# Convolution start: zero borders of the padded input and the opening tap of the two vector-engine chunks moved to other engines

A Trainium2 kernel in raw Bass, reviewed for correctness before it was run.

## The reference

~~~python
import math
import jax, jax.numpy as jnp
from jax import lax
import numpy as np
D_MODEL = 1024
BATCH = 1
SEQ = 256
DEPTH = 2
ATTN_HEADS = 8
HEAD_DIM = 64
ATTN_WIDTH = ATTN_HEADS * HEAD_DIM
CONV_GROUPS = 8
CONV_WIDTH = D_MODEL - ATTN_WIDTH
CONV_KERNEL = 31
MIX_IN = 3 * ATTN_WIDTH + 2 * CONV_WIDTH
ROPE_THETA = 10000.0
MOBA_BLOCK = 256
MOBA_TOPK = 3
MOBA_Q_CHUNK = 32
PEER_HEADS = 8
PEER_NKEYS = 128
PEER_EXPERTS = PEER_NKEYS * PEER_NKEYS
PEER_QDIM = 256
PEER_HALF = PEER_QDIM // 2
PEER_TOPK = 16
PEER_TOK_CHUNK = 128
DEEPNORM_ALPHA = (2 * DEPTH) ** 0.25
DEEPNORM_BETA = (8 * DEPTH) ** -0.25
LN_EPS = 1e-5
kernel_name = "hymba_moba_conformer_peer_deepnorm"
def layer_norm(x, g, b):
    xf = x.astype(jnp.float32)
    mu = jnp.mean(xf, axis=-1, keepdims=True)
    xc = xf - mu
    var = jnp.mean(xc * xc, axis=-1, keepdims=True)
    y = xc * lax.rsqrt(var + LN_EPS) * g.astype(jnp.float32) + b.astype(jnp.float32)
    return y.astype(x.dtype)
def rope_tables(S):
    pos = jnp.arange(S, dtype=jnp.float32)
    inv = jnp.power(ROPE_THETA, -jnp.arange(0, HEAD_DIM, 2, dtype=jnp.float32) / HEAD_DIM)
    ang = pos[:, None] * inv[None, :]
    return jnp.cos(ang), jnp.sin(ang)
def apply_rope(t, cos, sin):
    tf = t.astype(jnp.float32)
    half = HEAD_DIM // 2
    t1, t2 = tf[..., :half], tf[..., half:]
    out = jnp.concatenate([t1 * cos - t2 * sin, t2 * cos + t1 * sin], axis=-1)
    return out.astype(t.dtype)
def split_heads(t, B, S):
    return t.reshape(B, S, ATTN_HEADS, HEAD_DIM).transpose(0, 2, 1, 3)
def moba_attention(q, k, v):
    B, H, S, Dh = q.shape
    nb = -(-S // MOBA_BLOCK)
    sp = nb * MOBA_BLOCK
    pad = ((0, 0), (0, 0), (0, sp - S), (0, 0))
    kb = jnp.pad(k, pad).reshape(B, H, nb, MOBA_BLOCK, Dh)
    vb = jnp.pad(v, pad).reshape(B, H, nb, MOBA_BLOCK, Dh)
    k_mean = jnp.mean(kb.astype(jnp.float32), axis=3)
    gate = jnp.einsum('bhsd,bhnd->bhsn', q.astype(jnp.float32), k_mean)
    q_blk = jnp.arange(S) // MOBA_BLOCK
    fully_past = jnp.arange(nb)[None, :] < q_blk[:, None]
    gate = jnp.where(fully_past, gate, -jnp.inf)
    n_sel = max(1, min(MOBA_TOPK, nb - 1))
    sel_score, sel_idx = lax.top_k(gate, n_sel)
    sel_valid = jnp.isfinite(sel_score)
    nc = S // MOBA_Q_CHUNK
    scale = HEAD_DIM ** -0.5
    b_ix = jnp.arange(B)[:, None, None, None]
    h_ix = jnp.arange(H)[None, :, None, None]
    def to_chunks(a):
        a = a.reshape(B, H, nc, MOBA_Q_CHUNK, *a.shape[3:])
        return jnp.moveaxis(a, 2, 0)
    def chunk_fn(args):
        q_c, idx_c, valid_c, start = args
        k_sel = kb[b_ix, h_ix, idx_c]
        v_sel = vb[b_ix, h_ix, idx_c]
        own = start // MOBA_BLOCK
        k_own = lax.dynamic_index_in_dim(kb, own, axis=2, keepdims=False)
        v_own = lax.dynamic_index_in_dim(vb, own, axis=2, keepdims=False)
        s_sel = jnp.einsum('bhqd,bhqrpd->bhqrp', q_c, k_sel,
                           preferred_element_type=jnp.float32) * scale
        s_sel = jnp.where(valid_c[..., None], s_sel, -jnp.inf)
        s_sel = s_sel.reshape(B, H, MOBA_Q_CHUNK, n_sel * MOBA_BLOCK)
        q_pos = start + jnp.arange(MOBA_Q_CHUNK)
        k_pos = own * MOBA_BLOCK + jnp.arange(MOBA_BLOCK)
        s_own = jnp.einsum('bhqd,bhpd->bhqp', q_c, k_own,
                           preferred_element_type=jnp.float32) * scale
        s_own = jnp.where(k_pos[None, :] <= q_pos[:, None], s_own, -jnp.inf)
        p = jax.nn.softmax(jnp.concatenate([s_sel, s_own], axis=-1), axis=-1).astype(v.dtype)
        p_sel = p[..., :n_sel * MOBA_BLOCK].reshape(B, H, MOBA_Q_CHUNK, n_sel, MOBA_BLOCK)
        p_own = p[..., n_sel * MOBA_BLOCK:]
        return (jnp.einsum('bhqrp,bhqrpd->bhqd', p_sel, v_sel)
                + jnp.einsum('bhqp,bhpd->bhqd', p_own, v_own))
    starts = jnp.arange(nc, dtype=jnp.int32) * MOBA_Q_CHUNK
    out = lax.map(chunk_fn, (to_chunks(q), to_chunks(sel_idx), to_chunks(sel_valid), starts))
    return jnp.moveaxis(out, 0, 2).reshape(B, H, S, Dh)
def conformer_conv(a, gate, w, b, g, beta):
    u = a * jax.nn.sigmoid(gate)
    u = lax.conv_general_dilated(u, w[:, None, :], window_strides=(1,),
                                 padding=[(CONV_KERNEL - 1, 0)],
                                 dimension_numbers=('NWC', 'WIO', 'NWC'),
                                 feature_group_count=CONV_WIDTH) + b
    return jax.nn.silu(layer_norm(u, g, beta))
def peer_ffn(x, w_q, sub_keys, u_tab, v_tab):
    B, S, D = x.shape
    q = (x @ w_q).reshape(B, S, PEER_HEADS, 2, PEER_HALF)
    s = jnp.einsum('bshcd,hckd->bshck', q, sub_keys, preferred_element_type=jnp.float32)
    top_s, top_i = lax.top_k(s, PEER_TOPK)
    comb = top_s[..., 0, :, None] + top_s[..., 1, None, :]
    comb = comb.reshape(B, S, PEER_HEADS, PEER_TOPK * PEER_TOPK)
    best_s, best_c = lax.top_k(comb, PEER_TOPK)
    i1 = jnp.take_along_axis(top_i[..., 0, :], best_c // PEER_TOPK, axis=-1)
    i2 = jnp.take_along_axis(top_i[..., 1, :], best_c % PEER_TOPK, axis=-1)
    expert = (i1 * PEER_NKEYS + i2).reshape(B, S, PEER_HEADS * PEER_TOPK)
    gates = jax.nn.softmax(best_s, axis=-1).reshape(B, S, PEER_HEADS * PEER_TOPK).astype(x.dtype)
    nc = S // PEER_TOK_CHUNK
    def to_chunks(a):
        a = a.reshape(B, nc, PEER_TOK_CHUNK, *a.shape[2:])
        return jnp.moveaxis(a, 1, 0)
    def chunk_fn(args):
        x_c, e_c, g_c = args
        u = u_tab[e_c]
        h = jax.nn.gelu(jnp.einsum('bcd,bced->bce', x_c, u), approximate=False)
        return jnp.einsum('bce,bced->bcd', g_c * h, v_tab[e_c])
    y = lax.map(chunk_fn, (to_chunks(x), to_chunks(expert), to_chunks(gates)))
    return jnp.moveaxis(y, 0, 1).reshape(B, S, D)
def setup_inputs(seed: int = 0) -> dict:
    key = jax.random.key(seed)
    ks = jax.random.split(key, 16)
    f32 = jnp.float32
    x = jax.random.normal(ks[0], (BATCH, SEQ, D_MODEL), f32)
    col_scale = jnp.concatenate([
        jnp.ones((2 * ATTN_WIDTH,), f32),
        jnp.full((ATTN_WIDTH,), DEEPNORM_BETA, f32),
        jnp.ones((2 * CONV_WIDTH,), f32)])
    w_in = jax.random.normal(ks[1], (DEPTH, D_MODEL, MIX_IN), f32) * D_MODEL ** -0.5 * col_scale
    conv_w = jax.random.normal(ks[2], (DEPTH, CONV_KERNEL, CONV_WIDTH), f32) * CONV_KERNEL ** -0.5
    conv_b = 0.01 * jax.random.normal(ks[3], (DEPTH, CONV_WIDTH), f32)
    conv_ln_g = 1.0 + 0.01 * jax.random.normal(ks[4], (DEPTH, CONV_WIDTH), f32)
    conv_ln_b = 0.01 * jax.random.normal(ks[5], (DEPTH, CONV_WIDTH), f32)
    w_out = jax.random.normal(ks[6], (DEPTH, D_MODEL, D_MODEL), f32) * D_MODEL ** -0.5 * DEEPNORM_BETA
    ln1_g = 1.0 + 0.01 * jax.random.normal(ks[7], (DEPTH, D_MODEL), f32)
    ln1_b = 0.01 * jax.random.normal(ks[8], (DEPTH, D_MODEL), f32)
    peer_wq = jax.random.normal(ks[9], (DEPTH, D_MODEL, PEER_HEADS * PEER_QDIM), f32) * D_MODEL ** -0.5
    peer_keys = jax.random.normal(ks[10], (DEPTH, PEER_HEADS, 2, PEER_NKEYS, PEER_HALF), f32) * PEER_HALF ** -0.5
    peer_u = jax.random.normal(ks[11], (DEPTH, PEER_EXPERTS, D_MODEL), f32) * D_MODEL ** -0.5
    peer_v = jax.random.normal(ks[12], (DEPTH, PEER_EXPERTS, D_MODEL), f32) * DEEPNORM_BETA
    ln2_g = 1.0 + 0.01 * jax.random.normal(ks[13], (DEPTH, D_MODEL), f32)
    ln2_b = 0.01 * jax.random.normal(ks[14], (DEPTH, D_MODEL), f32)
    return {"x": x, "w_in": w_in, "conv_w": conv_w, "conv_b": conv_b,
            "conv_ln_g": conv_ln_g, "conv_ln_b": conv_ln_b, "w_out": w_out,
            "ln1_g": ln1_g, "ln1_b": ln1_b, "peer_wq": peer_wq, "peer_keys": peer_keys,
            "peer_u": peer_u, "peer_v": peer_v, "ln2_g": ln2_g, "ln2_b": ln2_b}
def reference(x, w_in, conv_w, conv_b, conv_ln_g, conv_ln_b, w_out, ln1_g, ln1_b,
              peer_wq, peer_keys, peer_u, peer_v, ln2_g, ln2_b):
    B, S, _ = x.shape
    cos, sin = rope_tables(S)
    cuts = [ATTN_WIDTH, 2 * ATTN_WIDTH, 3 * ATTN_WIDTH, 3 * ATTN_WIDTH + CONV_WIDTH]
    for l in range(DEPTH):
        proj = x @ w_in[l]
        q, k, v, a, g = jnp.split(proj, cuts, axis=-1)
        q = apply_rope(split_heads(q, B, S), cos, sin)
        k = apply_rope(split_heads(k, B, S), cos, sin)
        attn = moba_attention(q, k, split_heads(v, B, S))
        attn = attn.transpose(0, 2, 1, 3).reshape(B, S, ATTN_WIDTH)
        conv = conformer_conv(a, g, conv_w[l], conv_b[l], conv_ln_g[l], conv_ln_b[l])
        mixed = jnp.concatenate([attn, conv], axis=-1) @ w_out[l]
        x = layer_norm(DEEPNORM_ALPHA * x + mixed, ln1_g[l], ln1_b[l])
        ffn = peer_ffn(x, peer_wq[l], peer_keys[l], peer_u[l], peer_v[l])
        x = layer_norm(DEEPNORM_ALPHA * x + ffn, ln2_g[l], ln2_b[l])
    return x
_drawn_inputs = setup_inputs
def setup_inputs(seed=0):
    import zlib
    import numpy as np
    out = dict(_drawn_inputs(seed))
    spreads = {}
    factors = {'conv_b': 2.841, 'conv_ln_g': 3.419, 'conv_ln_b': 3.476}
    for name, (base, spread) in spreads.items():
        noise = np.random.default_rng([zlib.crc32(name.encode()), seed]).standard_normal(out[name].shape)
        drawn = base * np.exp(spread * noise) if base else spread * noise
        out[name] = __import__('jax').numpy.asarray(drawn.astype(out[name].dtype))
    for name, factor in factors.items():
        out[name] = (out[name] * factor).astype(out[name].dtype)
    return out
~~~

## The kernel before

This version passed the check below.

Parts that the change does not touch are left out, as marked.

~~~python
from contextlib import ExitStack
import numpy as np
import concourse.bass as bass
from concourse import mybir
P = 128
SEQ, D, DEPTH = 256, 1024, 2
HEADS, DH = 8, 64
AW = HEADS * DH
CW = D - AW
TAPS = 31
PH, NK, TOPK = 8, 128, 16
HC = 2 * PH
ALPHA = (2 * DEPTH) ** 0.25
EPS = 1e-5
SCALE = DH ** -0.5
MASKED = -1e30
LOWEST = -3e38
TT = SEQ // P
KC = D // P
CT = CW // P
PAIRS = HEADS // 2
HALF = D // 2
AG0 = 0
QKV0 = AG0 + 2 * CT
WO0 = QKV0 + 3 * (KC // 2)
WQ0 = WO0 + KC
U0 = WQ0 + HC
V0 = U0 + NK
TILES = V0 + NK
RING = 4
HALF_TILES = U0 + NK - WQ0
UNITS = HALF_TILES // 2
RAW_RING, UNIT_SLOTS, UNIT_SEMS = 8, 8, 4
EARLY = 4
QP_BANKS = 3
BOUND_UNIT = 2.0 ** -26
LEAST = 2.0 ** -100
EXPONENT = 0x7F800000
LN_REACH = float(D) ** 0.5
HI_LEAD, LO_LEAD = 3, 2
WHI_LEAD, WLO_LEAD = 2, 1
GROUP = 8
GROUPS = SEQ // GROUP
GROUP_TILES = NK // 2 // GROUPS
TURN_GROUPS = RING // GROUP_TILES
TABLE_BLOCKS = 6
SHIFTS, SHIFTED = 4, 3
STRIP = P // SHIFTS
WINDOW = 288
TAP_STEPS = (2, 8, 8)
assert SHIFTS * TAP_STEPS[-1] == TAPS + 1
PE_SHARE = SHIFTS * TAP_STEPS[0]
REACH = [SHIFTS * (steps - 1) + SEQ for steps in TAP_STEPS]
assert max(REACH) + SHIFTS - 1 <= WINDOW
PER_CHUNK = TAPS + 3
TOTALS = CW // STRIP
DVE_TAPS = ((0, 0, 4, 3, 4, 4, 4, 3), (4, 4, 4, 4, 2, 6, 4, 4))
assert sum(map(sum, DVE_TAPS)) == 2 * TAPS - PE_SHARE
PROBS_RING = 4
TURNS = NK // RING
LAST = TURNS - 1
TOP_GROUPS = 4
SUM_BEHIND = 4
AT_START, AT_NORM = (20, 4), (0, 44)
AHEAD_CLOCK, AT_NORM_AHEAD = (5, 22), (0, 0)
KEEP_X = 5
CONV_BEHIND = 5
SCORE_GROUPS = HC // TOP_GROUPS
PAIR_HEADS = 2
EXP_TURN, CHOSEN_TURN = 11, 13
G_TURN = TURNS // 2
A_RESTS = ((0, 1, 1, 1), (1, 1, 1, 0)) + ((1, 1, 1, 1), (1, 1, 1, 0)) * 3
B_RESTS = ((1, 1, 1, 1),) * 4
C_RESTS = (0, 1, 0, 1, 0, 1, 0, 1) * 2
MATCH_SUMS = 4
V_TILES = NK // 2
V_GROUPS = V_TILES // RING
V_TURN = TURNS - V_GROUPS
V_RAW_GROUPS, V_SLOTS = 3, 4
V_RAW = V_RAW_GROUPS * RING
V_AHEAD = 2
X_ADDED_AT = (5, 6)
PARTS = 2
GATE_UNIT = 2.0 ** 15
SEG = NK // 2
WIDE, NARROW = 4, 4
WIDE_SUMS = WIDE * TOPK
SUMS = WIDE_SUMS + (TOPK - WIDE) * NARROW
assert (WIDE + 1) * (NARROW + 1) > TOPK
DVE_STEPS = 431
class Signal:
    def __init__(self, ctx, nc, name, per_layer, unit=1, primed=0):
        self.sem = ctx.enter_context(nc.semaphore(name))
        self.per_layer, self.unit, self.primed = per_layer, unit, primed
        self.one = (self.sem, unit)
    def __call__(self, layer, k):
        return self.sem, (layer * self.per_layer + k + self.primed) * self.unit
class Steps:
    def __init__(self, engine, sem, base, per_turn):
        self.engine, self.sem, self.per_turn = engine, sem, per_turn
        self.base, self.n = base, 0
    def __call__(self, instruction):
        instruction.then_inc(self.sem, 1)
        self.n += 1
        return self.n
    def settle(self, n=None):
        self.engine.wait_ge(self.sem, self.base + (self.n if n is None else n))
    def settle_alone(self, held):
        self.settle()
        self.engine.sem_inc(held, 1)
    def turn(self, i, per_turn):
        return Steps(self.engine, self.sem, self.base + self.n + i * per_turn, per_turn)
    def ended(self, turn, turns=1):
        assert turn.n == turn.per_turn, (turn.n, turn.per_turn)
        self.n += turns * turn.n
def build(nc, x_in, stream, keys_t, conv_p, ln_p, rope, causal, x1_dram, out):
    f32, f32r, u32, bf16, f16 = (mybir.dt.float32, mybir.dt.float32r, mybir.dt.uint32,
                                 mybir.dt.bfloat16, mybir.dt.float16)
    ALU, ACT = mybir.AluOpType, mybir.ActivationFunctionType
    X = mybir.AxisListType.X
    ds = bass.ds
    ctx = ExitStack()
    with ctx:
# ... lines 124 to 248 left out
        bank = [ctx.enter_context(nc.psum_tensor(f"bank{n}", [P, 512], f32)) for n in range(8)]
# ... lines 250 to 269 left out
        unit_in = [signal(f"unit_in{s}", 2 * len(range(s, UNITS - EARLY // 2, UNIT_SEMS)), 16)
                   for s in range(UNIT_SEMS)]
        early_in = [signal(f"early_raw_in{q}", 2, 16) for q in range(EARLY // 2)]
        squared, summed_ps = signal("unit_squared", UNITS), signal("unit_sum_ps", UNITS)
        bound_made = signal("unit_bound_made", UNITS)
        unit_made, back_made = signal("unit_made", UNITS), signal("unit_back_made", UNITS)
        sums_made = signal("bound_sums_made", 1)
        peaks_found, x_unit = signal("x_peaks_found", 2), signal("x_unit_made", 5)
        x_power = signal("x_power_made", 1)
        hi_done = signal("hi_done", TILES)
        lo_done = [signal(f"lo_done{j}", TILES // RING) for j in range(RING)]
        tile_used = signal("tile_used", TILES, primed=RING)
        x_loaded = [signal(f"x_loaded{t}", 1, 16) for t in range(TT)]
        consts_made = signal("consts_made", 1)
        pool_setup = signal("pool_setup", 1)
        x_ready = signal("x_ready", 2 * TT, primed=2 * TT)
        first_summed = signal("first_tokens_summed", 2)
        half_summed = signal("second_tokens_half_summed", 2)
        rope_in, ln1_in = signal("rope_in", 1, 16), signal("ln1_params_in", 2, 16)
        conv_in = signal("conv_params_in", 1, 16)
        keys_in = signal("keys_in", 1, 16)
        ln2_in = signal("ln2_params_in", 2, 16)
        xt_ps, xt_hi, xt_lo = signal("xt_ps", 8), signal("xt_hi", 8), signal("xt_lo", 8)
        sig_done, conv_u = signal("sigmoid_done", CT), signal("conv_u", CT)
        rotated, v_done = signal("rotated", 2 * TT), signal("v_done", TT)
        qk_ps, qk_done = signal("qk_t_ps", 4), signal("qk_t_done", 4)
        sc_ps = signal("scores_ps", HEADS)
        masks_made, eps_made = signal("masks_made", 3), signal("eps_made", 1)
        max_done, exp_done = signal("max_done", HEADS), signal("exp_done", 2 * HEADS)
        pr_done, pt_ps = signal("probs_done", HEADS), signal("probs_t_ps", HEADS)
        pt_done, pv_ps = signal("probs_t_done", HEADS), signal("pv_ps", PAIRS)
        mix_hi, mix_lo = signal("mixed_hi", PAIRS), signal("mixed_lo", PAIRS)
        mix_conv_hi, mix_conv = signal("mixed_conv_hi", CT), signal("mixed_conv", CT)
        acc_done, mean_ps = signal("conv_done", 1), signal("conv_mean_ps", 1)
        centred, sq_done = signal("conv_centred_done", 1), signal("conv_squares_done", 1)
        sums_ps, sums_out = signal("chunk_sums_ps", 2), signal("chunk_sums_out", 2)
        var_ps, var_done = signal("conv_var_ps", 1), signal("conv_var_done", 1)
        std_done, normed = signal("conv_std_done", 1), signal("conv_normed", CT)
        silu_done = signal("silu_done", CT)
        ln_meaned, ln_squared = signal("ln_mean", 2 * TT), signal("ln_squares", 2 * TT)
        ln_root = signal("ln_root", 2 * TT)
        x1_ready = signal("x1_ready", 2 * TT)
        x1_kept, x1_back = signal("x1_in_dram", TT, 16), signal("x1_back", TT, 16)
        u_kept = [signal(f"u_in_dram{n}", 1, 16) for n in range(SHIFTED)]
        shifted_in = [signal(f"shifted_u_in{n}", SHIFTS, 16) for n in range(SHIFTED)]
        four_taps_in = signal("four_taps_in", SHIFTS, 16)
        strips_summed = signal("strip_sums", SHIFTS - 1)
        spread_made, conv_ps = signal("spread_taps_made", SHIFTED), signal("conv_ps", SHIFTED)
        conv_out = signal("conv_ps_out", 2)
# ... lines 319 to 329 left out
        act_held = ctx.enter_context(nc.semaphore("act_held"))
        pe_held = ctx.enter_context(nc.semaphore("pe_held"))
        dve_held = ctx.enter_context(nc.semaphore("dve_held"))
        pool_held = ctx.enter_context(nc.semaphore("pool_held"))
        dve_steps = ctx.enter_context(nc.semaphore("dve_steps"))
# ... lines 335 to 364 left out
        def _(sp):
# ... lines 366 to 376 left out
            for layer in range(DEPTH):
                first = layer * turns
                if layer:
                    sp.wait_ge(*tile_used(layer - 1, TILES))
                sp.dma_start(conv_sb[:, :, :], conv_p[ds(layer * P, P), :]).then_inc(*conv_in.one)
                for s in range(SHIFTS):
                    column = (CT - SHIFTED) * PER_CHUNK + s
# ... lines 384 to 403 left out
                for f in range(EARLY, HALF_TILES):
# ... lines 405 to 408 left out
                    elif f < EARLY + RAW_RING:
                        sp.wait_ge(*tile_used(layer, n - 3 * RING + 1))
                    else:
                        before = n - RAW_RING
# ... lines 413 to 445 left out
            sp.wait_ge(*out_done(0, 2 * TT))
        @block.gpsimd
        def _(pool):
            nc.gpsimd.iota(iota[:, :], pattern=[[1, P]], base=0, channel_multiplier=0,
                           allow_small_or_imprecise_dtypes=True)
            nc.gpsimd.memset(ones[:, :], 1.0 / CW)
            nc.gpsimd.memset(tri_f[:, :], 0.0)
            nc.gpsimd.memset(ident[:, :], 0.0).then_inc(*pool_setup.one)
            pool.wait_ge(*pool_setup(0, 1))
            nc.gpsimd.affine_select(out=tri_f[:, :], in_=tri_f[:, :], compare_op=ALU.is_ge,
                                    fill=MASKED, base=0, pattern=[[-1, P]], channel_multiplier=1)
            nc.gpsimd.affine_select(out=ident[:, :], in_=ident[:, :], compare_op=ALU.not_equal,
                                    fill=1.0, base=0, pattern=[[-1, P]], channel_multiplier=1)\
              .then_inc(*consts_made.one)
            def diagonal(s):
                return ident[:, s * STRIP:(s + 1) * STRIP]
            pool.wait_ge(*consts_made(0, 1))
            nc.gpsimd.tensor_tensor(strip_sum[:, :], diagonal(0), diagonal(1), ALU.add)\
              .then_inc(*strips_summed.one)
            pool.wait_ge(*strips_summed(0, 1))
            nc.gpsimd.tensor_tensor(strip_part[:, :], strip_sum[:, :], diagonal(2), ALU.add)\
              .then_inc(*strips_summed.one)
            pool.wait_ge(*strips_summed(0, 2))
            nc.gpsimd.tensor_tensor(strip_sum[:, :], strip_part[:, :], diagonal(3), ALU.add)\
              .then_inc(*strips_summed.one)
            for layer in range(DEPTH):
                def unit_to_half(q):
                    slot = slice(q % UNIT_SLOTS, q % UNIT_SLOTS + 1)
                    pool.wait_ge(*bound_made(layer, q + 1))
                    nc.gpsimd.tensor_scalar(whole_number(to_half[:, slot]),
                                            whole_number(bound[:, slot]), -1.0, float(191 << 23),
                                            ALU.mult, ALU.add).then_inc(*unit_made.one)
                unit_to_half(0)
                pool.wait_ge(*peaks_found(layer, 2))
                nc.gpsimd.tensor_scalar(w_unit[:, 0:1], x_peak[:, 0:1], x_peak[:, 1:2], LEAST,
                                        ALU.add, ALU.max).then_inc(*w_made.one)
                nc.gpsimd.tensor_scalar(x_peak[:, 2:3], x_peak[:, 0:1], LN_REACH, x_peak[:, 1:2],
                                        ALU.mult, ALU.add).then_inc(*x_unit.one)
                pool.wait_ge(*x_unit(layer, 1))
                nc.gpsimd.tensor_scalar(x_peak[:, 3:4], x_peak[:, 2:3], LEAST, None, ALU.max)\
                  .then_inc(*x_unit.one)
                pool.wait_ge(*x_power(layer, 1))
                nc.gpsimd.tensor_scalar(whole_number(x_peak[:, 5:6]), whole_number(x_peak[:, 4:5]),
                                        -1.0, float(268 << 23), ALU.mult, ALU.add)\
                  .then_inc(*x_unit.one)
                nc.gpsimd.tensor_scalar(x_peak[:, 6:7], x_peak[:, 4:5], 2.0 ** -15, None,
                                        ALU.mult).then_inc(*x_unit.one)
                pool.wait_ge(*x_unit(layer, 4))
                nc.gpsimd.tensor_scalar(x_peak[:, 7:8], whole_number(x_peak[:, 6:7]),
                                        float(-63 << 23), None, ALU.add).then_inc(*x_unit.one)
                pool.wait_ge(*x_unit(layer, 5))
                for q in range(UNITS):
                    if q:
                        unit_to_half(q)
                    slot = slice(q % UNIT_SLOTS, q % UNIT_SLOTS + 1)
                    nc.gpsimd.tensor_scalar(whole_number(from_half[:, slot]),
                                            whole_number(bound[:, slot]), x_peak[:, 7:8], None,
                                            ALU.add).then_inc(*back_made.one)
                pool.wait_ge(*reach_made(layer, 1))
                nc.gpsimd.tensor_scalar(w_unit[:, 3:4], whole_number(w_unit[:, 1:2]), -1.0,
                                        float(309 << 23), ALU.mult, ALU.add).then_inc(*w_made.one)
                pool.wait_ge(*u_top(layer, 1))
                pool.wait_ge(*w_made(layer, 2))
                nc.gpsimd.tensor_scalar(w_unit[:, 4:5], whole_number(w_unit[:, 2:3]), -1.0,
                                        w_unit[:, 3:4], ALU.mult, ALU.add).then_inc(*w_made.one)
                pool.wait_ge(*w_made(layer, 3))
                nc.gpsimd.tensor_scalar(whole_number(w_unit[:, 5:6]), w_unit[:, 4:5],
                                        float(250 << 23), float(1 << 23), ALU.min, ALU.max)\
                  .then_inc(*w_made.one)
                pool.wait_ge(*w_made(layer, 4))
                nc.gpsimd.tensor_scalar(w_unit[:, 6:7], w_unit[:, 5:6], 1.0 / GATE_UNIT, None,
                                        ALU.mult).then_inc(*w_made.one)
# ... lines 518 to 520 left out
                def w_rest(i, j):
                    pool.wait_ge(*whi_done(layer, RING * i + (j + 1)))
                    nc.gpsimd.tensor_tensor(
                        ws[:, j, 1, :], h[:, ds(i * (RING * SEQ) + j * SEQ, SEQ)],
                        ws[:, j, 0, :].bitcast(f32), ALU.subtract).then_inc(*wlo_done.one)
                def half_w_rest(b):
                    pool.wait_ge(*whi_done(layer, b + 1))
                    nc.gpsimd.tensor_tensor(
                        w_half[:, b % RING, 1, :], h[:, b * SEQ:(b + 1) * SEQ],
                        w_half[:, b % RING, 0, :], ALU.subtract).then_inc(*wlo_done.one)
                def v_scale(g):
                    if g == 0:
                        pool.wait_ge(*w_made(layer, 6))
                    pool.wait_ge(*v_bound_made(layer, g + 1))
                    nc.gpsimd.tensor_scalar(whole_number(v_to_half[:, v_slot(g)]),
                                            whole_number(v_bound[:, v_slot(g)]), -1.0,
# ... lines 537 to 554 left out
        def _(act):
# ... lines 556 to 558 left out
            for layer in range(DEPTH):
                def head(turn, j, following=False):
# ... lines 561 to 566 left out
                    act.wait_ge(*raw_in[j](layer, turn - after + 1))
                    act.wait_ge(*tile_used(layer, RING * turn + (j - RING + 1)))
                    nc.scalar.activation(hi[:, j, :], raw[:, j, :], ACT.Copy).then_inc(*hi_done.one)
                def slot_of(f):
                    return slice(f // 2 % UNIT_SLOTS, f // 2 % UNIT_SLOTS + 1)
                def half_head(f):
                    n = WQ0 + f
                    act.wait_ge(*unit_made(layer, f // 2 + 1))
                    act.wait_ge(*tile_used(layer, n - RING + 1 if f else WO0))
                    nc.scalar.activation(half_parts(n)[:, 0, :], raw_of(f), ACT.Copy,
                                         scale=to_half[:, slot_of(f)]).then_inc(*hi_done.one)
                def square(q):
                    if q:
# ... lines 580 to 589 left out
                def x_head(layer, done, t, c):
# ... lines 591 to 593 left out
                    if done:
                        act.wait_ge(*x_unit(layer, 4))
                        nc.scalar.activation(xt_half[:, here[0], here[1], here[2]], src, ACT.Copy,
                                             scale=x_peak[:, 5:6]).then_inc(*xt_hi.one)
                    else:
                        nc.scalar.activation(xt[:, here[0], here[1], here[2]], src, ACT.Copy)\
                          .then_inc(*xt_hi.one)
                def root(which, t):
# ... lines 602 to 607 left out
                    nc.scalar.activation(ln_std[:, t:t + 1], ln_squares[:, t:t + 1], ACT.Sqrt,
                                         scale=1.0 / D, bias=eps[:, :]).then_inc(*ln_root.one)
                if layer == 0:
                    act.wait_ge(*eps_made(0, 1))
                if layer == 0:
                    head(0, AG0)
                    x_head(0, 0, 0, 0)
                x_head(layer, 0, 0, 1)
                x_head(layer, 0, 1, 0)
                x_head(layer, 0, 1, 1)
                for n in range(AG0 + (2 if layer else 1), AG0 + HI_LEAD):
                    head(0, n)
                def qk_transposed(c):
                    act.wait_ge(*qk_ps(layer, c + 1))
                    pairs = slice(2 * (c % 2), 2 * (c % 2) + 2)
                    src = acc_banks[c][:, :].rearrange("p (k t) -> p k t", k=2)
                    nc.scalar.activation((q_t, k_t)[c // 2][:, pairs, :], src, ACT.Copy)\
                      .then_inc(*qk_done.one)
                def kept_columns(n, s=0, width=WINDOW):
                    return x1_dram[0:P, n * WINDOW + s:n * WINDOW + s + width]
                def keep_u(n):
                    act.wait_ge(*conv_u(layer, CT - SHIFTED + n + 1))
                    act.dma_start(kept_columns(n), u_pad[:, CT - SHIFTED + n, :])\
                       .then_inc(*u_kept[n].one)
                def load_shifted(n):
                    act.wait_ge(*u_kept[n](layer, 1))
                    for s in range(SHIFTS):
                        act.dma_start(shifted[n][s * STRIP:(s + 1) * STRIP, :, 0:REACH[n]],
                                      kept_columns(n, s, REACH[n])
                                      .rearrange("(b c) t -> c b t", c=STRIP))\
                           .then_inc(*shifted_in[n].one)
                for n in range(AG0, QKV0):
                    head(0, n + HI_LEAD)
                    c = (n - AG0) // 2
                    if (n - AG0) % 2:
                        act.wait_ge(*tile_used(layer, n + 1))
                        nc.scalar.activation(sg[:, c, :], ag_banks[c][1][:, 0:SEQ],
                                             ACT.Sigmoid).then_inc(*sig_done.one)
                    if n == AG0 + 4:
                        keep_u(0)
                    if n == AG0 + 5:
                        load_shifted(0)
                    if n == AG0 + 6:
                        keep_u(1)
                def conv_from_ps(c):
                    act.wait_ge(*conv_ps(layer, c))
                    nc.scalar.activation(acc[:, c, :], conv_banks[c][:, 0:SEQ], ACT.Identity,
                                         scale=1.0, bias=conv_sb[:, c, TAPS:TAPS + 1])\
                      .then_inc(*conv_out.one)
                for m in range(KC):
                    head(0, QKV0 + m + HI_LEAD)
                    if m == 0:
                        keep_u(2)
                        load_shifted(1)
                    if m == 2:
                        load_shifted(2)
                    if m == CONV_BEHIND + 1:
                        conv_from_ps(2)
                        conv_from_ps(3)
# ... lines 667 to 722 left out
                exps(0)
                act.wait_ge(*tile_used(layer, WO0))
                for t in range(TT):
                    nc.scalar.activation(v_sb[:, t, :], bank[4 + t][:, :], ACT.Copy)\
# ... lines 727 to 777 left out
                def query_out(n):
                    act.wait_ge(*tile_used(layer, n + 1))
                    act.wait_ge(*back_made(layer, (n - WQ0) // 2 + 1))
                    nc.scalar.activation(qp_t[:, n - WQ0, :], acc_banks[(n - WQ0) % QP_BANKS][:, 0:SEQ],
# ... lines 782 to 802 left out
                def gelu(b):
                    f = U0 - WQ0 + b
                    act.wait_ge(*tile_used(layer, U0 + b + 1))
                    act.wait_ge(*back_made(layer, f // 2 + 1))
                    nc.scalar.activation(h[:, b * SEQ:(b + 1) * SEQ],
                                         ring_banks[b % RING][:, 0:SEQ], ACT.Gelu,
                                         scale=from_half[:, slot_of(f)]).then_inc(*gelu_done.one)
                def next_square(b):
                    f = U0 - WQ0 + b
# ... lines 812 to 849 left out
                def w_head(i, j):
                    i, j = i + j // RING, j % RING
                    act.wait_ge(*tile_used(layer, RING * i + (V0 + j - RING + 1)))
                    nc.scalar.activation(ws[:, j, 0, :], h[:, ds(i * (RING * SEQ) + j * SEQ, SEQ)],
                                         ACT.Copy).then_inc(*whi_done.one)
# ... lines 855 to 865 left out
                def half_v_head(m):
                    n, g, slot = v_place(m)
                    act.wait_ge(*v_made(layer, g + 1))
                    act.wait_ge(*tile_used(layer, n - RING + 1))
                    nc.scalar.activation(half_w[:, slot, 0, :], v_raw_of(m), ACT.Copy,
                                         scale=v_to_half[:, v_slot(g)]).then_inc(*hi_done.one)
                def half_w_head(b):
                    act.wait_ge(*tile_used(layer, V0 + b - RING + 1))
                    nc.scalar.activation(w_half[:, b % RING, 0, :], h[:, b * SEQ:(b + 1) * SEQ],
                                         ACT.Copy).then_inc(*whi_done.one)
# ... lines 876 to 932 left out
        def _(dve):
# ... lines 934 to 946 left out
            for layer in range(DEPTH):
# ... lines 948 to 988 left out
                def v_sums_out(g, t):
                    done = 2 * TT * (g + 1)
                    if t == 0:
                        dve.wait_ge(*tile_used(layer, V0 + V_TILES + RING * (g + 1)))
                        if g < 0:
                            dve.wait_ge(*wlo_done(layer, SEG))
# ... lines 995 to 1030 left out
                def layer_norm(which, gain, shift, last):
# ... lines 1032 to 1059 left out
                                x[:, t, cols], x[:, t, cols], ln_rstd[:, t:t + 1],
                                shift[:, cols], ALU.mult, ALU.add).then_inc(*last.one)
                    dve.wait_ge(*first_summed(layer, which + 1))
                    summed(0, 0)
                    summed(0, 1)
                    centred_gain(0)
                    dve.wait_ge(*half_summed(layer, which + 1))
                    summed(1, 0)
                    scaled_shift(0)
                    dve.wait_ge(*tile_used(layer, (WQ0, TILES)[which]))
                    summed(1, 1)
                    centred_gain(1)
                    scaled_shift(1)
                if layer == 0:
                    rest(0, AG0)
                    x_rests(0)
                    for t in range(TT):
                        dve.wait_ge(*x_loaded[t](0, 1))
                        dve.sem_inc(*x_ready.one)
                        dve.sem_inc(*x_ready.one)
                else:
                    x_rests(0)
                    rest(0, AG0)
                rest(0, AG0 + 1)
                step(vec.memset(u_pad[:, :, 0:TAPS - 1], 0.0))
                step(vec.memset(u_pad[:, :, TAPS - 1 + SEQ:WINDOW], 0.0))
                tap, tap_step, tapped = [0, PE_SHARE], [0, 0], [0]
                def taps(count, chunks):
                    for _ in range(count):
                        left = [(TAPS - tap[c], c) for c in range(chunks) if tap[c] < TAPS]
                        other = [pair for pair in left if pair[1] != tapped[0]]
                        c = max(other or left)[1]
                        n = tap[c]
                        window, weight = u_pad[:, c, n:n + SEQ], conv_sb[:, c, n:n + 1]
                        if n == (0, PE_SHARE)[c]:
                            tap_step[c] = step(vec.tensor_scalar(
                                acc[:, c, :], window, weight, conv_sb[:, c, TAPS:TAPS + 1],
                                ALU.mult, ALU.add))
                        else:
                            step.settle(tap_step[c])
                            tap_step[c] = step(vec.scalar_tensor_tensor(
                                acc[:, c, :], window, weight, acc[:, c, :], ALU.mult, ALU.add))
                        tap[c], tapped[0] = n + 1, c
                def rotate(banks, dst, before, tokens=range(TT)):
                    for t in tokens:
                        if before + t:
                            dve.wait_ge(*rotated(layer, before + t))
                        src = banks[t][:, :].rearrange("p (h a d) -> p h a d", a=2, d=DH // 2)
                        cos = rope_sb[:, t, 0, :][:, None, :].to_broadcast([P, HEADS, DH])
                        sin = rope_sb[:, t, 1, :].rearrange("p (a d) -> p a d", a=2)
                        m2v = m2[:, :].rearrange("p (h a d) -> p h a d", a=2, d=DH // 2)
                        step(vec.tensor_tensor(m1[:, :].rearrange("p (h d) -> p h d", d=DH),
                                               banks[t][:, :].rearrange("p (h d) -> p h d", d=DH),
                                               cos, ALU.mult))
                        for a in range(2):
                            step(vec.tensor_tensor(
                                m2v[:, :, a, :], src[:, :, 1 - a, :],
                                sin[:, a, :][:, None, :].to_broadcast([P, HEADS, DH // 2]),
                                ALU.mult))
                        step.settle()
                        vec.tensor_tensor(dst[:, t, :], m1[:, :], m2[:, :], ALU.add)\
                           .then_inc(*rotated.one)
                def spread_taps():
                    dve.wait_ge(*four_taps_in(layer, SHIFTS))
                    dve.wait_ge(*strips_summed(0, SHIFTS - 1))
                    past = slice(PER_CHUNK + TAPS - SHIFTS + 1, SHIFTED * PER_CHUNK - SHIFTS,
                                 PER_CHUNK)
                    step(vec.memset(four_taps[(SHIFTS - 1) * STRIP:, :, past], 0.0))
# ... lines 1128 to 1137 left out
                for m, count in enumerate(DVE_TAPS[0]):
# ... lines 1139 to 1141 left out
                    if m == 2:
                        dve.wait_ge(*conv_in(layer, 1))
                    c = m // 2
                    if c < CT - 1:
# ... lines 1146 to 1154 left out
                for m, count in enumerate(DVE_TAPS[1]):
                    rest(0, QKV0 + m + LO_LEAD)
                    taps(count, 2)
                    if m == 5:
                        dve.wait_ge(*rope_in(layer, 1))
                        dve.wait_ge(*tile_used(layer, QKV0 + 4))
                        rotate(bank[0:2], q_sb, 0)
                step.settle(tap_step[1])
# ... lines 1163 to 1195 left out
                rest(0, WO0 - 2)
                dve.wait_ge(*tile_used(layer, QKV0 + KC))
                rotate(bank[2:4], k_sb, TT, (0,))
                dve.wait_ge(*mean_ps(layer, 1))
                vec.scalar_tensor_tensor(
                    xc[:, :, :], total_bank[:, None, 0:SEQ].to_broadcast([P, CT, SEQ]),
                    -float(TOTALS), acc[:, :, :], ALU.mult, ALU.add).then_inc(*centred.one)
                rotate(bank[2:4], k_sb, TT, (1,))
                rest(0, WO0 - 1)
# ... lines 1205 to 1524 left out
        def _(pe):
# ... lines 1526 to 1531 left out
            for layer in range(DEPTH):
# ... lines 1533 to 1537 left out
                def transpose_x(ready, t, c):
# ... lines 1539 to 1543 left out
                    last.then_inc(*xt_ps.one)
                def weight(part, slot, k):
                    return (hi, lo)[part][:, slot, k * P:(k + 1) * P]
                def half_weight(part, slot, k):
# ... lines 1548 to 1551 left out
                def unit_sum(first, turn=0):
# ... lines 1553 to 1556 left out
                    mm(unit_bank(first), sums_of[:, :], upper, start=True, stop=True)\
                      .then_inc(*summed_ps.one)
                def tile_by_x(slot, dst, weight=weight, xt=xt, between=None):
                    for k in range(KC):
                        if between and k == SUM_BEHIND:
# ... lines 1562 to 1564 left out
                        last = mm(dst, weight(1, slot, k), xt[:, k, 0, :], start=False,
                                  stop=k == KC - 1)
                    last.then_inc(*tile_used.one)
                def half_tile(slot, dst, between=None):
                    tile_by_x(slot, dst, half_weight, xt_half, between)
                def first_by_x(n0, dsts, done, ready, clock_products, weight=weight, xt=xt,
                               between=None):
                    tiles = list(enumerate(dsts, n0))
# ... lines 1573 to 1603 left out
                    for c in range(2):
                        pe.wait_ge(*xt_lo(layer, done + 2 + c + 1))
                        for n, dst in tiles:
# ... lines 1607 to 1610 left out
                            if ends:
                                last.then_inc(*tile_used.one)
                    for n, dst in tiles[1:] if between else tiles:
                        low_by_high(n, dst, True).then_inc(*tile_used.one)
                def tokens_by_tile(t, slot, stationary, chunks, banks, first, final):
                    for n, (k, col, c) in enumerate(chunks):
# ... lines 1617 to 1624 left out
                def by_tile(slot, stationary, chunks, banks, first, final):
                    for t in range(TT):
                        last = tokens_by_tile(t, slot, stationary, chunks, banks[t], first, final)
                    last.then_inc(*tile_used.one)
                def half_tokens(t, slot, columns, banks, first, final):
                    tok = slice(t * P, (t + 1) * P)
# ... lines 1631 to 1639 left out
                def last_tiles(wait, stationary=None, behind_second=None):
# ... lines 1641 to 1654 left out
                    for c in range(2):
                        for j in range(RING):
                            last = piece_of(1, j, halves[c:c + 1])
                            if c == 1:
                                last.then_inc(*tile_used.one)
                            elif j == RING - 1:
                                last.then_inc(*half_summed.one)
# ... lines 1662 to 1684 left out
                def conv_chunk(n):
                    pe.wait_ge(*spread_made(layer, n + 1))
                    pe.wait_ge(*shifted_in[n](layer, SHIFTS))
                    dst = conv_banks[CT - SHIFTED + n]
                    for k in range(TAP_STEPS[n]):
# ... lines 1690 to 1694 left out
                def qkv_half(n, t):
# ... lines 1696 to 1701 left out
                    if t == TT - 1:
                        last.then_inc(*tile_used.one)
                def qkv_tile(n):
                    for t in range(TT):
# ... lines 1706 to 1716 left out
                for m in range(KC):
                    if m % 4 == 0:
                        pe.wait_ge(*conv_u(layer, m // 4 + 1))
                    qkv_tile(QKV0 + m)
                    if m == 1:
                        pe.wait_ge(*conv_u(layer, CT))
                    if m == CONV_BEHIND:
                        for n in range(SHIFTED):
# ... lines 1725 to 1762 left out
                def conv_project(c, t):
# ... lines 1764 to 1769 left out
                    if t == TT - 1:
                        last.then_inc(*tile_used.one)
                pe.wait_ge(*conv_out(layer, 2))
                pe.wait_ge(*acc_done(layer, 1))
# ... lines 1774 to 1913 left out
                def half_v_turn(g):
                    for j in range(RING):
                        v_ready(V_TURN + g, j)
                        for t in range(TT):
                            last = half_tokens(t, j, range(2), v_accs(g)[t], j == 0,
                                               j == RING - 1)
                        last.then_inc(*tile_used.one)
                        if j == 2 and g + V_AHEAD < V_GROUPS:
                            v_sum_of(g + V_AHEAD)
# ... lines 1923 to 1946 left out
def kernel(x, w_in, conv_w, conv_b, conv_ln_g, conv_ln_b, w_out, ln1_g, ln1_b,
# ... lines 1948 to 1951 left out
    L = DEPTH
# ... lines 1953 to 1970 left out
    args = [nc.dram_tensor(f"in_{name}", a.shape, mybir.dt.float32, kind="ExternalInput").ap()
            for name, a in arrays.items()]
    result = nc.dram_tensor("result", (SEQ, D), mybir.dt.float32, kind="ExternalOutput").ap()
    x1_dram = nc.dram_tensor("x1_kept", (SEQ, D), mybir.dt.float32, kind="Internal").ap()
# ... lines 1975 to 1978 left out
~~~

## The change

The change takes four instructions per layer off VectorE, the engine that carries most of the convolution taps of chunks 0 and 1. The zero borders of `u_pad` are written by GpSimd at the start of each layer. The first tap of chunks 0 and 1, which also adds the bias, becomes a ScalarE `Identity` activation with the tap weight as scale and the convolution bias as bias. Two new signals, `pads_made` and `first_tap`, carry the ordering, and VectorE continues from the second tap.

~~~diff
--- before.py
+++ after.py
@@ -47,8 +47,9 @@
 SHIFTS, SHIFTED = 4, 3
 STRIP = P // SHIFTS
 WINDOW = 288
 TAP_STEPS = (2, 8, 8)
+FIRST_TAP = (0, SHIFTS * TAP_STEPS[0])
 assert SHIFTS * TAP_STEPS[-1] == TAPS + 1
 PE_SHARE = SHIFTS * TAP_STEPS[0]
 REACH = [SHIFTS * (steps - 1) + SEQ for steps in TAP_STEPS]
 assert max(REACH) + SHIFTS - 1 <= WINDOW
@@ -86,9 +87,9 @@
 WIDE, NARROW = 4, 4
 WIDE_SUMS = WIDE * TOPK
 SUMS = WIDE_SUMS + (TOPK - WIDE) * NARROW
 assert (WIDE + 1) * (NARROW + 1) > TOPK
-DVE_STEPS = 431
+DVE_STEPS = 427
 class Signal:
     def __init__(self, ctx, nc, name, per_layer, unit=1, primed=0):
         self.sem = ctx.enter_context(nc.semaphore(name))
         self.per_layer, self.unit, self.primed = per_layer, unit, primed
@@ -290,8 +291,9 @@
         keys_in = signal("keys_in", 1, 16)
         ln2_in = signal("ln2_params_in", 2, 16)
         xt_ps, xt_hi, xt_lo = signal("xt_ps", 8), signal("xt_hi", 8), signal("xt_lo", 8)
         sig_done, conv_u = signal("sigmoid_done", CT), signal("conv_u", CT)
+        pads_made, first_tap = signal("u_pads_made", 2), signal("first_tap_done", 2)
         rotated, v_done = signal("rotated", 2 * TT), signal("v_done", TT)
         qk_ps, qk_done = signal("qk_t_ps", 4), signal("qk_t_done", 4)
         sc_ps = signal("scores_ps", HEADS)
         masks_made, eps_made = signal("masks_made", 3), signal("eps_made", 1)
@@ -468,8 +470,12 @@
             pool.wait_ge(*strips_summed(0, 2))
             nc.gpsimd.tensor_tensor(strip_sum[:, :], strip_part[:, :], diagonal(3), ALU.add)\
               .then_inc(*strips_summed.one)
             for layer in range(DEPTH):
+                if layer:
+                    pool.wait_ge(*tile_used(layer - 1, TILES))
+                nc.gpsimd.memset(u_pad[:, :, 0:TAPS - 1], 0.0).then_inc(*pads_made.one)
+                nc.gpsimd.memset(u_pad[:, :, TAPS - 1 + SEQ:WINDOW], 0.0).then_inc(*pads_made.one)
                 def unit_to_half(q):
                     slot = slice(q % UNIT_SLOTS, q % UNIT_SLOTS + 1)
                     pool.wait_ge(*bound_made(layer, q + 1))
                     nc.gpsimd.tensor_scalar(whole_number(to_half[:, slot]),
@@ -635,11 +641,23 @@
                         act.dma_start(shifted[n][s * STRIP:(s + 1) * STRIP, :, 0:REACH[n]],
                                       kept_columns(n, s, REACH[n])
                                       .rearrange("(b c) t -> c b t", c=STRIP))\
                            .then_inc(*shifted_in[n].one)
+                def first_tap_of(c):
+                    if c == 0:
+                        act.wait_ge(*conv_in(layer, 1))
+                        act.wait_ge(*pads_made(layer, 2))
+                    act.wait_ge(*conv_u(layer, c + 1))
+                    n = FIRST_TAP[c]
+                    nc.scalar.activation(acc[:, c, :], u_pad[:, c, n:n + SEQ], ACT.Identity,
+                                         scale=conv_sb[:, c, n:n + 1],
+                                         bias=conv_sb[:, c, TAPS:TAPS + 1])\
+                      .then_inc(*first_tap.one)
                 for n in range(AG0, QKV0):
                     head(0, n + HI_LEAD)
                     c = (n - AG0) // 2
+                    if n in (AG0 + 2, AG0 + 4):
+                        first_tap_of(c - 1)
                     if (n - AG0) % 2:
                         act.wait_ge(*tile_used(layer, n + 1))
                         nc.scalar.activation(sg[:, c, :], ag_banks[c][1][:, 0:SEQ],
                                              ACT.Sigmoid).then_inc(*sig_done.one)
@@ -1080,22 +1098,18 @@
                 else:
                     x_rests(0)
                     rest(0, AG0)
                 rest(0, AG0 + 1)
-                step(vec.memset(u_pad[:, :, 0:TAPS - 1], 0.0))
-                step(vec.memset(u_pad[:, :, TAPS - 1 + SEQ:WINDOW], 0.0))
                 tap, tap_step, tapped = [0, PE_SHARE], [0, 0], [0]
                 def taps(count, chunks):
                     for _ in range(count):
                         left = [(TAPS - tap[c], c) for c in range(chunks) if tap[c] < TAPS]
                         other = [pair for pair in left if pair[1] != tapped[0]]
                         c = max(other or left)[1]
                         n = tap[c]
                         window, weight = u_pad[:, c, n:n + SEQ], conv_sb[:, c, n:n + 1]
-                        if n == (0, PE_SHARE)[c]:
-                            tap_step[c] = step(vec.tensor_scalar(
-                                acc[:, c, :], window, weight, conv_sb[:, c, TAPS:TAPS + 1],
-                                ALU.mult, ALU.add))
+                        if n == FIRST_TAP[c]:
+                            dve.wait_ge(*first_tap(layer, c + 1))
                         else:
                             step.settle(tap_step[c])
                             tap_step[c] = step(vec.scalar_tensor_tensor(
                                 acc[:, c, :], window, weight, acc[:, c, :], ALU.mult, ALU.add))
~~~

## The check

The check is the build for the chip, then a run in the instruction-level simulator with its race detector on. The run must end, and the outputs must be finite and agree with the reference within bounds. The ways it can end:

A. it passes
B. a data race: two accesses to the same memory (SBUF, PSUM or DRAM) that nothing orders, a PSUM bank conflict among them
C. a semaphore race: a wait that different increments can meet, or an increment or clear that is not ordered with a wait and can change what the wait sees
D. deadlock or hang: instructions wait on each other for ever, whether the build finds the cycle, the simulator stops, or the run times out
E. NaN or inf turns up in an output or on the way
F. wrong values: finite, but they differ from the reference by more than the check allows
G. a read of memory that was never written or still holds another tile's data, or an access out of bounds
H. the build refuses the kernel: no space, an operand or instruction that the hardware rules do not allow, or a check of the builder such as low-precision accumulation
I. the chip stops the program with an error

## The review, before the run

**Borders, layer 0.** GpSimd writes columns 0:30 and 286:288 of `u_pad`, and each memset increments `pads_made`. ScalarE waits for `pads_made(layer, 2)` in `first_tap_of(0)`, so the threshold is 2 and then 4. That matches two increments per layer. VectorE has no wait of its own on the borders. It passes `first_tap(layer, c + 1)` before its first accumulating tap, and ScalarE gave that increment after waiting for the borders. The chain is closed.

**Borders read by DMA.** `keep_u` sends the whole 288-column window. Its first call is at `AG0 + 4`, after `first_tap_of(0)` at `AG0 + 2` in the same ScalarE stream, so the borders are finished by then. The shifted loads end before column 3 + 284 = 287, so they read column 286 of the right border, which matters and is covered.

**Borders, layer 1.** GpSimd waits for `tile_used(layer - 1, TILES)`.
- Tap reads of layer 0 lead to `acc_done`, which PE waits for long before its last tile.
- The ScalarE tap read leads through `first_tap` to VectorE and onward the same way.
- The DMA reads lead through `u_kept` and `shifted_in` to PE.
- If `u_pad` shares space with `h`, the `h` reads by ScalarE and GpSimd feed PE before those last tiles.

**Least trusted place.** The old VectorE memset came after all of the second layer norm. The new one can run during that norm, since its guard waits for nothing that VectorE does in it. An overlap of `u_pad` with that norm's gain, shift or scratch would be a race, and the allocation is not shown. SP reloads `conv_sb` for the next layer under the same guard, which supports the author's choice without proving it.

**`acc`.** ScalarE writes chunk c after `conv_u(layer, c + 1)`, which VectorE gives in the current layer, past all its `acc` work of the previous one. PE's reads of the old `acc` were closed by `mean_ps`. VectorE reads the new value only after `first_tap`. Chunks 2 and 3 are written elsewhere.

**`conv_sb`.** ScalarE waits for `conv_in(layer, 1)` itself. The next layer's reload waits for the last tile, which follows the ScalarE read by way of `first_tap` and `acc_done`.

**Deadlock.** At n = 2 ScalarE first runs head 5, which needs two used tiles. Those tiles' low parts precede the tap loop on VectorE. It then waits for `conv_u` 1, which needs the sigmoid at n = 1 and at most low part 4, whose head also ran at n = 1. VectorE's taps start at m = 2 (`DVE_TAPS[0]` opens 0, 0, 4), so chunk 0 must already exist before it waits for `first_tap` 1. For chunk 1, ScalarE waits for `conv_u` 2 at n = 4, exactly where `keep_u(0)` already waited for it. In layer 1 GpSimd's extra wait concerns PE's layer 0 tiles, whose GpSimd work precedes it in program order. No cycle found.

**Counts.** Two memsets and two opening taps leave the step counter: 431 − 4 = 427. `taps` still counts the opening tap as one and advances `tap` and `tapped`, so the 54 turns stand. `tap_step[c]` stays 0, so the second tap's `settle(0)` waits only for the layer base, which is harmless because `first_tap` orders it. `FIRST_TAP` is (0, 8), matching `tap = [0, PE_SHARE]`. At n = 2 and 4, c is 1 and 2, so `c - 1` selects chunks 0 and 1.

**Operands and numerics.** The Trainium skill's "ScalarE: Activation LUTs" page gives activation as func(scale·in + bias), with both allowed as per-partition pointers. `conv_from_ps` already uses `Identity` with such a bias. The single fused rounding is at least as accurate as before. GpSimd touches only SBUF here. The semaphores visible, with two more, look short of the 256 on the core, of which some are reserved.

Chances: A 83%, B 8%, C 1%, D 3%, E 1%, F 2%, G 1%, H 1%, I 0%.

Forecast: A

## The result

The version passed the check. It also gave the right result on a Trainium2 chip.

## Which parts matter

Each of these was run through the same check:

- the change without its part at lines 1084 to 1097 (from `step(vec.memset(u_pad[:, :, 0:TAPS - 1], 0.0))`) of the kernel before: was refused by the build ("AssertionError: 431 /   line 1993, in kernel: build(nc, *args, x1_dram, result) /   line 950, in build: @block.vector")

## Why

The check passed, with the race detector on, and the result on a Trainium2 chip was right. The reasons below come from the printed code. The one run with a part left out bears only on the instruction count.

**Borders of `u_pad`.** GpSimd now writes columns 0 to 29 and 286 to 287. Each of its two memsets ends in `.then_inc(*pads_made.one)`. The signal is declared with two increments per layer, and ScalarE waits in `act.wait_ge(*pads_made(layer, 2))`, so the thresholds are 2 and 4.

VectorE has no wait on the borders and needs none. It passes `dve.wait_ge(*first_tap(layer, c + 1))` before its first accumulating tap, and ScalarE gives that increment only after its own wait on the borders. The memsets leave columns 30 to 285, 256 of them, for VectorE's chunk data, whose write is not printed; there the two writers do not overlap.

The DMA in `keep_u` reads all 288 columns. ScalarE first issues it at `n == AG0 + 4`, after `first_tap_of(0)` at `AG0 + 2` in the same stream. `keep_u` itself has no wait on the borders; the DMA relies on this order.

**Borders in the second layer.** `pool.wait_ge(*tile_used(layer - 1, TILES))` holds GpSimd's memsets of the second layer behind layer 0's last tile. Layer 0's reads by ScalarE and VectorE reach PE through `first_tap` and `acc_done`. The DMA reads reach PE through `shifted_in`. Whether these reads need that wait is not shown (not run): GpSimd's layer 0 waits on `whi_done`, in `w_rest` and `half_w_rest`, already appear to stand behind tiles that PE takes after its wait on `acc_done`.

**`acc`.** The opening write of chunks 0 and 1 moves from VectorE to ScalarE, so VectorE's own earlier waits no longer separate it from VectorE's older reads. `act.wait_ge(*conv_u(layer, c + 1))` replaces that order, because VectorE gives this layer's `conv_u` after its `acc` work of the layer before. PE's older reads had already been closed by VectorE's wait on `mean_ps`. In the other direction, `first_tap` lets VectorE read the new value.

**`conv_sb`.** ScalarE now reads the weights early, and it carries its own `act.wait_ge(*conv_in(layer, 1))`. Nothing printed shows that VectorE's wait at `m == 2` would have covered the read of chunk 0's weights. SP's reload for the second layer waits for layer 0's last tile, which lies behind the ScalarE read.

**No cycle.** In ScalarE's order, the sigmoid of chunk 0 at n = 1 and head 5 at n = 2 come before `first_tap_of(0)`. VectorE's `DVE_TAPS[0]` starts 0, 0, 4, so its first wait on `first_tap` falls at m = 2. For chunk 1, ScalarE's wait on the second `conv_u` stands where `keep_u(0)` already had the same wait. The exact place of `conv_u` in VectorE's loop is not printed. That the run ended shows there is no cycle.

**Counts.** VectorE loses two memsets and two opening taps per layer, so `DVE_STEPS` falls from 431 to 427. This is the point that the run decides. With lines 1084 to 1097 of the old kernel kept and the rest changed, the build stopped with "AssertionError: 431". The constant and the VectorE edit therefore have to go together.

`taps` still spends a turn on the opening tap, so the total of 54 turns in `DVE_TAPS` stands. `tap_step[c]` is 0 at the second tap, so `settle` gives no order there, and `first_tap` gives it instead.

**Numbers.** `Identity` with the weight as scale and the bias as bias computes the same product and sum as the old `tensor_scalar`, apart from rounding. `FIRST_TAP` is (0, 8), equal to the start of `tap`.

**Not settled.** Where `u_pad` lies beside other buffers is not shown. No run removed a single wait, so it is not shown that each one is needed. No timing is shown either.

## On a chip

A simulator pass leaves open whether `Identity` on the chip, with scale and bias both as per-partition operands, gives the values the kernel needs; the Trainium skill's page "ScalarE: Activation LUTs" says a function missing from the active table set does not fault but writes wrong results, though it lists identity among the fillers of every set. The chip run reported above gave the right result. It says nothing about speed, and nothing shown says whether other timings were tried.

## The review in hindsight

The forecast was right. The deciding step was the transitive chain: "VectorE has no wait of its own on the borders. It passes `first_tap(layer, c + 1)` before its first accumulating tap, and ScalarE gave that increment after waiting for the borders." The same check was made for the DMA in `keep_u`, for `acc` across layers and for `conv_sb`.

The count "431 − 4 = 427" is borne out by the run with the VectorE edit left out, which the build refused at 431.

The place named as least trusted, an overlap of `u_pad` with the buffers of the second layer norm, did not turn into a race. The review rightly said that the allocation was not shown, and it kept 8% on B. Its remark that SP's reload under the same guard "supports the author's choice without proving it" is weak support, since that reload concerns another buffer. Nothing in the forecast rested on it alone.

## What to carry to other kernels

When an instruction moves to another engine, list every order that its old program position gave for free: against earlier readers and writers of its output, against the writes of its operands both before and after it, and against later readers and writers of its output. Find the semaphore that now gives each one, following chains through a third engine. In a loop over layers, ask also what holds the new engine back from starting the next layer's write too early. If the kernel asserts an instruction count per engine, change the constant together with the code; here the build refused the half-made change.
